# A change to a kernel

A Trainium2 kernel in Tile. Each change is traced through the code before it is run; then its result is given, and at the end why.

## The inputs

From the reference program:

~~~python
D_MODEL = 1024
BATCH = 1
SEQ = 2048
DEPTH = 1
GLA_HEADS = 4
GLA_DK = 64
GLA_DV = 128
GLA_KEY_W = GLA_HEADS * GLA_DK
GLA_VAL_W = GLA_HEADS * GLA_DV
GLA_GATE_RANK = 16
GLA_GATE_NORMALIZER = 16.0
GLA_CHUNK = 64
POOL_GROUPS = 4
POOL_WINDOWS = (2, 4, 8, 16)
POOL_W = D_MODEL // 2
POOL_GW = POOL_W // POOL_GROUPS
IN_WIDTHS = (GLA_KEY_W, GLA_KEY_W, GLA_VAL_W, GLA_VAL_W, GLA_GATE_RANK, POOL_W, D_MODEL, D_MODEL)
D_IN = sum(IN_WIDTHS)
N_GROUPS = 4
EXPERTS_PER_GROUP = 8
N_EXPERTS = N_GROUPS * EXPERTS_PER_GROUP
TOP_K_IN_GROUP = 2
D_EXPERT = 256
MOE_BLOCK = 128
NORM_EPS = 1e-6
kernel_name = "hybrid_gla_pool_hmoe_block"
_drawn_inputs = setup_inputs
def setup_inputs(seed: int = 0) -> dict:
    key = jax.random.key(seed)
    ks = jax.random.split(key, 24)
    L, D = DEPTH, D_MODEL
    nrm = lambda k, shape, s: jax.random.normal(k, shape, jnp.float32) * s
    return {
        "x": nrm(ks[0], (BATCH, SEQ, D), 1.0),
        "norm1_g": 1.0 + nrm(ks[1], (L, D), 0.05),
        "w_in": nrm(ks[2], (L, D, D_IN), D ** -0.5),
        "w_alpha_up": nrm(ks[3], (L, GLA_GATE_RANK, GLA_KEY_W), GLA_GATE_RANK ** -0.5),
        "b_alpha": nrm(ks[4], (L, GLA_KEY_W), 0.1),
        "gla_norm_g": 1.0 + nrm(ks[5], (L, GLA_VAL_W), 0.05),
        "w_gla_branch": nrm(ks[6], (L, GLA_VAL_W, D), GLA_VAL_W ** -0.5),
        "pool_w": nrm(ks[7], (L, POOL_GROUPS, POOL_GW, POOL_GW), POOL_GW ** -0.5),
        "pool_scale": 1.0 + nrm(ks[8], (L, POOL_W), 0.05),
        "w_pool_branch": nrm(ks[9], (L, POOL_W, D), POOL_W ** -0.5),
        "w_out": nrm(ks[10], (L, D, D), D ** -0.5),
        "norm2_g": 1.0 + nrm(ks[11], (L, D), 0.05),
        "w_router_group": nrm(ks[12], (L, D, N_GROUPS), D ** -0.5),
        "b_router_group": nrm(ks[13], (L, N_GROUPS), 0.01),
        "w_router_expert": nrm(ks[14], (L, N_GROUPS, D, EXPERTS_PER_GROUP), D ** -0.5),
        "b_router_expert": nrm(ks[15], (L, N_GROUPS, EXPERTS_PER_GROUP), 0.01),
        "w_exp_gate": nrm(ks[16], (L, N_EXPERTS, D, D_EXPERT), D ** -0.5),
        "w_exp_up": nrm(ks[17], (L, N_EXPERTS, D, D_EXPERT), D ** -0.5),
        "w_exp_down": nrm(ks[18], (L, N_EXPERTS, D_EXPERT, D), D_EXPERT ** -0.5),
        "norm_f_g": 1.0 + nrm(ks[19], (D,), 0.05),
    }
def setup_inputs(seed=0):
    import zlib
    import numpy as np
    out = dict(_drawn_inputs(seed))
    spreads = {}
    factors = {'b_router_group': 6.509, 'b_router_expert': 4.598}
    for name, (base, spread) in spreads.items():
        noise = np.random.default_rng([zlib.crc32(name.encode()), seed]).standard_normal(out[name].shape)
        drawn = base * np.exp(spread * noise) if base else spread * noise
        out[name] = __import__('jax').numpy.asarray(drawn.astype(out[name].dtype))
    for name, factor in factors.items():
        out[name] = (out[name] * factor).astype(out[name].dtype)
    return out
~~~

## The kernel

This version passes the check below. Parts that the changes do not touch are left out, as marked.

~~~python
from contextlib import ExitStack
import numpy as np
import concourse.bass as bass
from concourse import mybir
F32 = mybir.dt.float32
F16 = mybir.dt.float16
BF16 = mybir.dt.bfloat16
I32 = mybir.dt.int32
AF = mybir.ActivationFunctionType
OP = mybir.AluOpType
AX = mybir.AxisListType
PSUM = bass.MemoryType.PSUM
D = 1024
KT = 8
TB = 512
TT = TB // 128
NE = 32
RW = 56
CAP = 128 + RW
PW = 1024
EPS = 1e-6
WSC = 64.0
ASC = 16.0
# ... lines 24 to 40 stand in the diff
        self.pp = e(tc.tile_pool(name="pp", bufs=1, space=PSUM))
        self.mix = ExitStack()
        m = self.mix.enter_context
        self.early = ExitStack()
        self.ce = self.early.enter_context(tc.tile_pool(name="ce", bufs=1))
# ... lines 46 to 54 stand in the diff
        return self.pp.tile([128, 512], F32, name="acc", bufs=4)
    def aux(self):
        return self.pp.tile([128, 512], F32, name="aux", bufs=4)
    def auxh(self):
        return self.pp.tile([128, 1024], F16, name="auxh", tag="aux", bufs=4)
    def consts(self):
        nc, cp, A = self.nc, self.cp, self.A
        V, S, P = nc.vector, nc.scalar, nc.gpsimd
        self.g1 = self.ce.tile([128, D], F32, name="g1r")
        nc.sync.dma_start(self.g1, A["g1r"].to_broadcast([128, D]))
        V.tensor_scalar(self.g1, self.g1, ASC, None, op0=OP.mult)
        self.mhalf = cp.tile([128, 16], F32, name="mhalf")
# ... lines 67 to 69 left out
        self.ident = cp.tile([128, 128], F32, name="ident")
        V.tensor_scalar(self.ident, dif, 0.0, None, op0=OP.is_equal)
        self.identh = cp.tile([128, 128], F16, name="identh")
        V.tensor_copy(self.identh, self.ident)
    def consts2(self):
        nc, cp, A = self.nc, self.cp, self.A
        V, S, P = nc.vector, nc.scalar, nc.gpsimd
        dif = self.dif
        self.cst = cp.tile([128, 10], F32, name="cst")
        nc.sync.dma_start(self.cst, A["cst"])
        self.caus = self.ce.tile([128, 128], I32, name="caus")
        V.tensor_scalar(self.caus, dif, 0.0, None, op0=OP.is_ge)
        self.tri = self.cx.tile([128, 128], BF16, name="tri")
        V.tensor_scalar(self.tri, dif, 0.0, None, op0=OP.is_gt)
        self.onesb = cp.tile([128, 128], BF16, name="onesb")
        V.memset(self.onesb, 1.0)
        self.rmask = self.ce.tile([128, TB], BF16, name="rmask")
# ... lines 87 to 97 stand in the diff
        t1 = cp.tile([128, 16], F32, name="t1")
        P.iota(t1, pattern=[[1, 16]], base=1, channel_multiplier=0, allow_small_or_imprecise_dtypes=True)
        self.ratio = cp.tile([128, 4, 16], F32, name="ratio")
# ... lines 101 to 106 left out
        self.wau = self.ce.tile([128, 256], F32, name="wau")
        nc.sync.dma_start(self.wau, A["wau"])
        self.wa = self.small_split("wa", A["wa"], 256)
        self.pw = self.small_split("pw", A["pw"], 512)
        self.wr = self.small_split("wr", A["wr"], 288)
        self.brow = self.cx.tile([128, 36], F32, name="brow")
        nc.sync.dma_start(self.brow, A["brow"].to_broadcast([128, 36]))
        self.St = [[self.ce.tile([128, 256], F32, name=f"S{p}{i}") for i in range(2)] for p in range(2)]
# ... lines 115 to 117 left out
        self.sT = [self.ce.tile([128, 512], F32, name=f"sT{i}") for i in range(2)]
        for i in range(2):
            P.memset(self.sT[i], 0.0)
        self.halo = cp.tile([128, 4, 16], F32, name="halo")
        V.memset(self.halo, 0.0)
        self.nsc = 0
        self.route_consts()
# ... lines 125 to 173 stand in the diff
        if dma:
            for i in range(2):
                getattr(nc, self.TQ).dma_start(dst(i), hh[i], transpose=True)
            return
        for i in range(2):
            pt = self.auxh()
            for k in range(KT):
                nc.tensor.transpose(pt[:, k * 128:(k + 1) * 128], hh[i][:, k * 128:(k + 1) * 128], self.identh)
            p3 = pt.rearrange("p (k t) -> p k t", k=KT)
            if i == 0:
                nc.scalar.activation(dst(i), p3, AF.Copy)
            else:
                nc.vector.tensor_copy(dst(i), p3)
    def x_load(self, b, t):
# ... lines 188 to 201 stand in the diff
        rhs = rhs or self.hT
        n = len(rhs)
        for k in range(n):
            for i, (a, c) in enumerate(self.PASSES):
                nc.tensor.matmul(ps, w(a, k), rhs[k][:, c], start=k == 0 and i == 0, stop=k == n - 1 and i == 2)
    def chunk(self, i):
        w = self.wsplit(self.A["wm"][i])
        return lambda a, k: w[:, a, k * 128:(k + 1) * 128]
    def p1a(self):
        nc = self.nc
        hT = self.hTn
        pa = self.aux()
        seq = [(k, a, c) for k in range(KT) for a, c in self.PASSES]
        for n, (k, a, c) in enumerate(seq):
            j = n % 4
            nc.tensor.matmul(pa[32 * j:32 * j + 32, :], self.wa[a][:, k * 32:(k + 1) * 32], hT[k][:, c],
                             start=n < 4, stop=n >= len(seq) - 4, tile_position=(0, 32 * j))
        asb = self.tmp()
# ... lines 220 to 226 stand in the diff
        for p in range(2):
            z = self.aux()
            nc.tensor.matmul(z, self.wau[:, p * 128:(p + 1) * 128], asb, start=True, stop=True)
            zs.append(z)
        for p in range(2):
            z = zs[p]
            ba = self.ba[:, p:p + 1]
            e = self.tmp()
            nc.scalar.activation(e, z, AF.Abs, bias=ba)
            nc.scalar.activation(e, e, AF.Exp, scale=-1.0)
            nc.scalar.activation(e, e, AF.Ln, bias=1.0)
            la = self.tmp()
            nc.vector.tensor_scalar(la, z, ba, 0.0, op0=OP.add, op1=OP.min)
            nc.vector.tensor_tensor(la, la, e, op=OP.subtract)
# ... lines 241 to 247 stand in the diff
            s = 1.0 / 16.0
            nc.scalar.activation(E[0], d, AF.Exp, scale=s)
            nc.scalar.activation(E[1], d, AF.Exp, scale=-s)
            nc.scalar.activation(E[2], B, AF.Exp, scale=s)
            d = self.tmp()
            d3 = d.rearrange("p (s t) -> p s t", s=TT)
            nc.vector.tensor_tensor(d3, B3, B3[:, :, 127:128].to_broadcast([128, TT, 128]), op=OP.subtract)
            nc.scalar.activation(E[3], d, AF.Exp, scale=-s)
            dec = self.xe.tile([128, TT, 1], F32, name="dec", bufs=4)
            nc.vector.tensor_copy(dec, E[2].rearrange("p (s t) -> p s t", s=TT)[:, :, 127:128])
            self.E.append(E)
            self.dec.append(dec)
    def p2q(self, p):
        nc = self.nc
        E = self.E[p]
        ps = self.acc()
        self.proj(self.chunk(Q0 + p), ps)
        qs = DSC * 0.125
        nc.vector.scalar_tensor_tensor(E[0], ps, qs, E[0], op0=OP.mult, op1=OP.mult)
        nc.vector.scalar_tensor_tensor(E[2], ps, qs, E[2], op0=OP.mult, op1=OP.mult)
    def p2k(self, p):
        nc = self.nc
        E = self.E[p]
        ps = self.acc()
        self.proj(self.chunk(K0 + p), ps)
        nc.vector.scalar_tensor_tensor(E[3], ps, DSC, E[3], op0=OP.mult, op1=OP.mult)
        nc.vector.scalar_tensor_tensor(E[1], ps, DSC, E[1], op0=OP.mult, op1=OP.mult)
    def p2t(self, p):
        nc = self.nc
# ... lines 277 to 283 stand in the diff
        nc = self.nc
        for k in range(KT):
            for i, (a, c) in enumerate(self.PASSES):
                nc.tensor.matmul(ps, lhs[k][:, c, t * 128:(t + 1) * 128], w[k // 2][:, a, (k % 2) * 512:(k % 2 + 1) * 512],
                                 start=k == 0 and i == 0, stop=k == KT - 1 and i == 2)
# ... lines 289 to 305 stand in the diff
        par = self.nsc % 2
        S0 = [self.St[p][par] for p in range(2)]
        S1 = [self.St[p][1 - par] for p in range(2)]
# ... lines 309 to 311 left out
        pq = [self.aux(), self.aux()]
        for p in range(2):
            for h in range(2):
                r = slice(h * 64, (h + 1) * 64)
                nc.tensor.matmul(pq[h][:, p * 128:(p + 1) * 128], self.E[p][1][r, c], self.E[p][0][r, c], start=True,
# ... lines 317 to 327 left out
        for p in range(2):
            for h in range(2):
                r = slice(h * 64, (h + 1) * 64)
                q = slice(h * 128, (h + 1) * 128)
                nc.vector.scalar_tensor_tensor(S1[p][r, q], S0[p][r, q], self.dec[p][r, s, :],
                                               pi[r, p * 128:(p + 1) * 128], op0=OP.mult, op1=OP.add)
        return S0, sT
    def gla_b(self, s, S0, sT):
        nc = self.nc
        c = slice(s * 128, (s + 1) * 128)
        v = self.v[s]
        po = self.aux()
        for p in range(2):
            nc.tensor.matmul(po[:, p * 256:(p + 1) * 256], self.E[p][2][:, c], S0[p], start=True, stop=False)
# ... lines 342 to 365 stand in the diff
        w = 2 << g
# ... lines 367 to 373 stand in the diff
        if b == 0:
# ... lines 375 to 429 stand in the diff
        nc = self.nc
        if t == 0:
            self.L = self.x2.tile([128, TT, 36], F32, name="L", bufs=1)
        pl = self.aux()
        for k in range(KT):
            for i, (a, c) in enumerate(self.PASSES):
                nc.tensor.matmul(pl[:, :36], h2[a][:, k], self.wr[c][:, k * 36:(k + 1) * 36],
                                 start=k == 0 and i == 0, stop=k == KT - 1 and i == 2)
        nc.vector.scalar_tensor_tensor(self.L[:, t], pl[:, :36], DSC, self.brow, op0=OP.mult, op1=OP.add)
# ... lines 439 to 490 stand in the diff
        def logits(t):
            self.logits(t, h2[t])
        def mm(t, hf):
# ... lines 494 to 500 stand in the diff
            s, n = self.weights(0), self.weights(1)
            for i in (0, 1, 3, 4):
                self.split1(s, i)
# ... lines 504 to 522 stand in the diff
            logits(3)
            self.route(b, 2, 1)
            self.route(b, 3, 1)
            self.mid.close()
            self.mq = self.ctx.enter_context(self.tc.tile_pool(name="mq", bufs=1))
            self.gf = self.mq.tile([128, D], F32, name="gfr")
            self.nc.sync.dma_start(self.gf, self.A["gfr"].to_broadcast([128, D]))
# ... lines 530 to 552 stand in the diff
    def route_consts(self):
        nc, cp = self.nc, self.cp
        V, P = nc.vector, nc.gpsimd
        self.c32 = cp.tile([128, 32], F32, name="c32")
        P.iota(self.c32, pattern=[[-1, 32]], base=32, channel_multiplier=0, allow_small_or_imprecise_dtypes=True)
        self.i32 = cp.tile([128, 32], F32, name="i32")
        P.iota(self.i32, pattern=[[1, 32]], base=0, channel_multiplier=0, allow_small_or_imprecise_dtypes=True)
        self.tok1 = cp.tile([128, self.NTT], F32, name="tok1")
        P.iota(self.tok1, pattern=[[128, self.NTT]], base=1, channel_multiplier=1, allow_small_or_imprecise_dtypes=True)
        self.slot = cp.tile([128, 256], F32, name="slot")
# ... lines 563 to 585 left out
    def rt(self, shape, dt=F32):
# ... lines 587 to 593 left out
        nc.vector.tensor_reduce(m, x, axis=AX.X, op=OP.max)
        k = self.rt(shape)
        nc.vector.tensor_tensor(k, x, m.to_broadcast(shape), op=OP.is_equal)
        nc.vector.tensor_tensor(k, k, cnt[:, None, :].to_broadcast(shape), op=OP.mult)
        m2 = self.rt(shape[:2] + [1])
        nc.vector.tensor_reduce(m2, k, axis=AX.X, op=OP.max)
        oh = self.rt(shape)
        nc.vector.tensor_tensor(oh, k, m2.to_broadcast(shape), op=OP.is_equal)
        return oh, m
    def route(self, b, t0=0, TT=TT):
        nc = self.nc
        V, S = nc.vector, nc.scalar
        L = self.L[:, t0:t0 + TT]
# ... lines 607 to 618 left out
        V.tensor_tensor(ohb, oh1, oh2, op=OP.add)
# ... lines 620 to 635 left out
        V.tensor_tensor(d, gl, gm.to_broadcast([128, TT, 4]), op=OP.subtract)
        e, f = self.rt([128, TT, 4]), self.rt([128, TT, 4])
        S.activation(e, d, AF.Sigmoid)
        S.activation(f, d, AF.Sigmoid, scale=-1.0)
        V.reciprocal(f, f)
        V.tensor_tensor(e, e, f, op=OP.mult)
        pg = self.rt([128, TT, 1])
        V.tensor_reduce(pg, e, axis=AX.X, op=OP.add)
        V.reciprocal(pg, pg)
        dl = self.rt([128, TT, 1])
        V.tensor_tensor(dl, m1, m2, op=OP.subtract)
        w2 = self.rt([128, TT, 2])
        S.activation(w2[:, :, 0:1], dl, AF.Sigmoid)
        self.end = [S.activation(w2[:, :, 1:2], dl, AF.Sigmoid, scale=-1.0).ins]
        V.tensor_tensor(fld[:, :, :, 1], w2, pg.to_broadcast([128, TT, 2]), op=OP.mult)
        sg = self.rt([128, TT, 1])
        V.tensor_tensor(sg, ex[:, :, 0:1], ex[:, :, 1:2], op=OP.is_lt)
        V.tensor_scalar(sg, sg, 2.0, -1.0, op0=OP.mult, op1=OP.add)
        V.tensor_tensor(fld[:, :, 0, 0:1], self.tok1[:, tb, None], sg, op=OP.mult)
        V.tensor_scalar(fld[:, :, 1, 0:1], fld[:, :, 0, 0:1], -1.0, None, op0=OP.mult)
        for i, oh in enumerate((oh1, oh2)):
            q = self.rt([128, TT, 32])
            V.tensor_tensor(q, oh, pr3, op=OP.mult)
# ... lines 659 to 665 stand in the diff
                Ak = self.x2.tile([128, 256], F32, name="Ak", bufs=2)
                V.tensor_scalar(Ak, self.slot, rk[:, t, i:i + 1], None, op0=OP.is_equal)
                st, sp = t == 0 and i == 0, t == TT - 1 and i == 1
                nc.tensor.matmul(pm[:, :64], Ak[:, :128], Bk[:, t].rearrange("p f e -> p (f e)"), start=st, stop=sp)
                for h in range(2):
                    rhs = Bk[:, t].rearrange("p f (c h e) -> p (f c) h e", h=2, e=8)[:, :, h]
                    nc.tensor.matmul(pe[h][:64, :32], Ak[:, 128 + 64 * h:192 + 64 * h], rhs, start=st, stop=sp)
        for T, p in ((self.Tm, pm[:, :64]), (self.Tr[0], pe[0][:64, :32]), (self.Tr[1], pe[1][:64, :32])):
            T2 = T.rearrange("p f e -> p (f e)")
            V.tensor_tensor(T2, T2, p, op=OP.add)
    def tables(self):
        mp, V = self.mp, self.nc.vector
# ... lines 678 to 690 left out
        V.tensor_scalar(t, self.tab[1][3], 2.0, None, op0=OP.mult)
# ... lines 692 to 694 left out
    def spill(self):
        nc, mp = self.nc, self.mp
        V = nc.vector
        T = lambda name, sh=[32], dt=F32: mp.tile([128] + sh, dt, name="s" + name)
        pc = self.aux()
# ... lines 700 to 714 left out
        V.tensor_tensor_scan(self.ct, one, self.nt, 0.0, op0=OP.mult, op1=OP.add)
# ... lines 716 to 723 left out
        for _, _, l, _ in self.tab:
# ... lines 725 to 727 left out
        V = self.nc.vector
# ... lines 729 to 743 left out
    def moe(self):
        tc = self.tc
        self.mp = self.ctx.enter_context(tc.tile_pool(name="mp", bufs=1))
# ... lines 747 to 761 left out
        E = mybir.EngineType
# ... lines 763 to 774 left out
    DM, TQ = (False, True, True, 2), "sync"
# ... lines 776 to 781 left out
    def load(self, src, down):
        f = self.mq.tile([128, PW], F32, name="msd", bufs=self.BSD) if down else self.mw.tile([128, PW], F32, name="mst", bufs=self.BST)
        self.nc.sync.dma_start(f, src)
        return f
# ... lines 786 to 794 left out
    def split(self, s):
        for i in self.ORDER:
            self.split1(s, i)
# ... lines 798 to 807 left out
    def rows(self, s, i):
        P = s["P"]
        ii, w, l, _ = self.tab[i == 2]
        c = P // 2 + P % 2 * 8 if i == 2 else s["e"][i]
        dst, ix = (self.out.rearrange("n (h c) -> (n h) c", h=2), self.half) if i == 2 else (self.out, ii)
# ... lines 813 to 821 left out
    def mo_x(self, s, i):
        nc, mp, P, H = self.nc, self.mp, s["P"], s["H"][i]
# ... lines 824 to 826 left out
        if i < 2:
            for a in range(2):
                pt = self.auxh()
# ... lines 830 to 851 left out
    def base(self, s, i):
        P = s["P"]
# ... lines 854 to 874 left out
        for o, ps in ((0, pg), (1, pu)):
# ... lines 876 to 882 left out
    def mo_act(self, s, h):
        nc, mp = self.nc, self.mp
        pg, pu = s["ps"][h]
        sg = mp.tile([128, 2 * CAP], F32, name="sg", bufs=2)
        nc.scalar.activation(sg, pg, AF.Sigmoid, scale=DSC)
        nc.vector.scalar_tensor_tensor(sg, pg, DSC, sg, op0=OP.mult, op1=OP.mult)
# ... lines 889 to 900 left out
    def mo_out(self, s, i, x, w):
        nc = self.nc
        for hf in range(2):
# ... lines 904 to 908 left out
            xh = x[:, hf * 512:(hf + 1) * 512]
# ... lines 910 to 912 left out
        ps = self.acc()
# ... lines 914 to 920 left out
        nc.vector.scalar_tensor_tensor(x, ps, w, x, op0=OP.mult, op1=OP.add)
    def finish(self, s, i):
        nc = self.nc
        x, o, _, l, nl = s["X"][i]
# ... lines 925 to 934 left out
        P = s["P"]
# ... lines 936 to 953 left out
    def overflow(self):
        nc, tc = self.nc, self.tc
        V = nc.vector
# ... lines 957 to 960 left out
        with tc.For_i(0, n):
# ... lines 962 to 985 left out
            pt = self.aux()
# ... lines 987 to 992 left out
            ii, w, _, _ = self.columns(tb, "o", mp)
# ... lines 994 to 1003 left out
            for a in range(2):
                pt = self.auxh()
# ... lines 1006 to 1014 left out
            V.tensor_scalar(self.it, self.it, 1.0, None, op0=OP.add)
        n = nc.values_load(self.tot[0:1, 1:2], min_val=0, max_val=nt, skip_runtime_bounds_check_because="0 or all tiles")
        with tc.For_i(0, n) as t:
            x = self.mxs[0]
            rows = self.out[bass.ds(t * 128, 128)]
            nc.sync.dma_start(x, rows)
            y, r = self.rstd(x)
            V.scalar_tensor_tensor(y, x, r, self.gf, op0=OP.mult, op1=OP.mult)
            nc.sync.dma_start(rows, y)
def hybrid(tc, A, out, NTOK=2048, cap=CAP, dbg=None):
    nc = tc.nc
# ... lines 1026 to 1036 stand in the diff
        tail = []
        for b in range(m.NB):
            tail = m.block(b, tail)
        m.mix.close()
        m.moe()
def layout(i):
    f = lambda a: np.asarray(a)
    w_in = f(i["w_in"])[0]
    def chan(w):
# ... lines 1046 to 1055 stand in the diff
    up = np.concatenate([up, np.zeros_like(up)] * 4, axis=0)
    col = lambda x: x.reshape(-1, 128).T
    wr = np.concatenate([f(i["w_router_group"])[0], f(i["w_router_expert"])[0].transpose(1, 0, 2).reshape(D, 32)], axis=1)
    we = np.concatenate([f(i["w_exp_gate"])[0].reshape(NE, 8, 128, 256).transpose(0, 2, 1, 3).reshape(NE, 128, 2048),
                         f(i["w_exp_up"])[0].reshape(NE, 8, 128, 256).transpose(0, 2, 1, 3).reshape(NE, 128, 2048),
                         f(i["w_exp_down"])[0].reshape(NE, 2, 128, 1024).transpose(0, 2, 1, 3).reshape(NE, 128, 2048)],
# ... lines 1062 to 1069 stand in the diff
        "wr": wr.reshape(8, 128, 36).transpose(1, 0, 2).reshape(128, 288),
        "brow": np.concatenate([f(i["b_router_group"])[0].ravel(), f(i["b_router_expert"])[0].ravel()])[None],
        "cst": np.concatenate([col(f(i["gla_norm_g"])[0]), col(f(i["pool_scale"])[0]),
                               col(f(i["b_alpha"])[0])], axis=1),
# ... lines 1074 to 1078 left out
    return {k: np.ascontiguousarray(v) for k, v in A.items()}
# ... lines 1080 to 1091 left out
~~~

## The check

Each version is built for the chip and then run in the instruction-level simulator with its race detector on. The run must end, and the outputs must be finite and agree with the reference within bounds. A version can fail by a data race, a semaphore race, a deadlock, NaN or inf, wrong values, a read of memory that it has not written, or a refusal by the build. The simulator fills memory that was never written with NaN and refuses most reads of bytes that still belong to an earlier tile. Tile gives a tile its slot at its first write; tiles of one tag take their slots in the order in which the code first writes them, while other ready work may be reordered; a deadlock over slots is found when the kernel is built. The race detector takes semaphore waits and drains, with what follows from them, as order. Queue order serves between TensorE's matmuls and transposes, except in the row-tile case below; on another engine it does not order a compute instruction's write after an earlier compute instruction's read, whatever the distance. It also counts as data races, when nothing orders them, two engines on one PSUM bank and 32-partition quadrant, reads included; two matmuls from different row tiles of one tiling mode into one bank and quadrant; and two Pool instructions in which different Q7 cores both read or both write the same 16 partitions, the cores being counted from each operand's start partition. A wait on an engine's compute instruction covers its earlier compute instructions. Most reads of SBUF or PSUM bytes last written under another tensor's name are refused, padding included.

## Change 1, to the kernel above

~~~diff
--- before.py
+++ after.py
@@ -24,17 +24,18 @@
 DSC = 1.0 / (WSC * ASC)
 BIG = 1.0e30
 OOB = 16384.0
-Q0, K0, U0, GG0, GP0, BR0, NCH = 0, 2, 4, 8, 16, 24, 32
-V0, R0, O0, NMV = 0, 4, 8, 16
+Q0, K0, U0 = 0, 2, 4
+V0, R0, GG0, GP0, O0, BG0, BP0 = 0, 4, 8, 16, 24, 32, 36
 class Mixer:
     def __init__(self, ctx, tc, A, NTOK, cap, out):
         self.ctx, self.tc, self.nc, self.A = ctx, tc, tc.nc, A
         self.NTOK, self.NB, self.cap, self.out = NTOK, NTOK // TB, cap, out
         self.NTT = NTOK // 128
         self.pools()
-        self.xl = [self.x_load(0, 0)]
+        self.xl = {0: self.x_load(0, 0)}
         self.consts()
-        self.xl += [self.x_load(0, t) for t in range(1, TT)]
+        for t in (2, 1, 3):
+            self.xl[t] = self.x_load(0, t)
     def pools(self):
         tc, e = self.tc, self.ctx.enter_context
         self.cp = e(tc.tile_pool(name="cp", bufs=1))
@@ -46,9 +47,7 @@
         self.xe = self.early.enter_context(tc.tile_pool(name="xe", bufs=1))
         self.cx = m(tc.tile_pool(name="cx", bufs=1, side="right"))
         self.x2 = m(tc.tile_pool(name="x2", bufs=1, side="right"))
-        self.xp = m(tc.tile_pool(name="xp", bufs=1, side="right"))
         self.mid = ExitStack()
-        self.vr = self.mid.enter_context(tc.tile_pool(name="vr", bufs=1, side="right"))
         self.wp = self.mid.enter_context(tc.tile_pool(name="wp", bufs=1, side="right"))
         self.H = tc.dram_tile([self.NTOK, 2, D], F16, name="h2d")
     def acc(self):
@@ -87,11 +86,12 @@
         V.memset(self.rmask, 1.0)
         for s in range(TT):
             V.memset(self.rmask[:, s * 128:s * 128 + 1], 0.0)
-        self.gg = cp.tile([128, 4], F32, name="gg")
-        V.tensor_scalar(self.gg, self.cst[:, 0:4], ASC, None, op0=OP.mult)
         self.ps = cp.tile([128, 4], F32, name="ps")
         V.tensor_scalar(self.ps, self.cst[:, 4:8], DSC * ASC, None, op0=OP.mult)
         self.ba = self.cst[:, 8:10]
+        self.ggr = self.ce.tile([128, 512], F32, name="ggr")
+        nc.sync.dma_start(self.ggr, A["ggr"].to_broadcast([128, 512]))
+        V.tensor_scalar(self.ggr, self.ggr, ASC, None, op0=OP.mult)
         self.g2 = self.cx.tile([128, D], F32, name="g2r")
         nc.sync.dma_start(self.g2, A["g2r"].to_broadcast([128, D]))
         V.tensor_scalar(self.g2, self.g2, ASC, None, op0=OP.mult)
@@ -125,49 +125,53 @@
     def small_split(self, name, src, n):
         nc = self.nc
         cx = self.cx if name == "wr" else self.ce
-        f = self.wp.tile([128, 1024], F32, name="wst", bufs=3)
+        f = self.wp.tile([128, 1024], F32, name="wst", bufs=self.NST)
         nc.sync.dma_start(f[:, :n], src)
         h = cx.tile([128, n], F16, name=name + "h")
         l = cx.tile([128, n], F16, name=name + "l")
         nc.scalar.activation(h, f[:, :n], AF.Copy, scale=WSC)
         nc.vector.scalar_tensor_tensor(l, f[:, :n], WSC, h, op0=OP.mult, op1=OP.subtract)
         return h, l
+    def stage(self, src):
+        f = self.wp.tile([128, 1024], F32, name="wst", bufs=self.NST)
+        self.nc.sync.dma_start(f, src)
+        return f
     def wsplit(self, src):
-        nc = self.nc
-        f = self.wp.tile([128, 1024], F32, name="wst", bufs=3)
-        nc.sync.dma_start(f, src)
-        w = self.wp.tile([128, 2, 1024], F16, name="wh", bufs=9)
+        return self.halves(self.stage(src))
+    def halves(self, f):
+        nc = self.nc
+        w = self.wp.tile([128, 2, 1024], F16, name="wh", bufs=self.NWH)
         nc.scalar.activation(w[:, 0], f, AF.Copy, scale=WSC)
         nc.vector.scalar_tensor_tensor(w[:, 1], f, WSC, w[:, 0], op0=OP.mult, op1=OP.subtract)
         return w
-    def tmp(self):
-        return self.x2.tile([128, TB], F32, name="tmp", bufs=5)
+    def et(self, shape=(128, TB), dt=F32):
+        return self.xe.tile(list(shape), dt, name="et", bufs=self.NET)
+    def bt(self, shape=(128, TB), dt=F32):
+        return self.x2.tile(list(shape), dt, name="bt", bufs=self.NBT)
+    tmp = bt
+    NST, NWH, NET, NBT = 7, 7, 20, 18
     def rms(self, ss, n, cnt):
         nc = self.nc
         r = self.x2.tile([128, 16], F32, name="rms", bufs=6)
         nc.vector.tensor_scalar(r[:, :n], ss, 1.0 / cnt, EPS, op0=OP.mult, op1=OP.add)
         nc.gpsimd.tensor_tensor(r[:, :n], r[:, :n], self.mhalf[:, :n], op=OP.pow)
         return r
-    def transposed_pair(self, dst, src_tiles, cols, gain):
-        nc = self.nc
-        pt = self.aux()
-        for i, x in enumerate(src_tiles):
-            nc.tensor.transpose(pt[:, i * 128:(i + 1) * 128], x[:, cols], self.ident)
-        nc.scalar.activation(dst[:, 0], pt, AF.Copy, scale=gain)
-        nc.vector.scalar_tensor_tensor(dst[:, 1], pt, gain, dst[:, 0], op0=OP.mult, op1=OP.subtract)
     def normed(self, x, g, store=None, quick=False):
         nc = self.nc
-        j = self.x2.tile([128, D], F16, name="junk", tag="tmp", bufs=5)
+        j = self.bt([128, D], F16)
         s = self.x2.tile([128, 1], F32, name="nss", bufs=4)
         nc.scalar.activation(j, x, AF.Square, accum_out=s)
         r = self.rms(s, 1, D)
         nc.vector.scalar_tensor_tensor(x, x, r[:, 0:1], g, op0=OP.mult, op1=OP.mult)
-        hh = [self.x2.tile([128, D], F16, name="hh", bufs=5) for _ in range(2)]
-        nc.scalar.activation(hh[0], x, AF.Copy)
-        (nc.vector if quick else nc.gpsimd).tensor_tensor(hh[1], x, hh[0], op=OP.subtract)
+        hh = self.hilo(x, nc.vector if quick else nc.gpsimd)
         if store is not None:
             for i in range(2):
                 nc.gpsimd.dma_start(store[:, i, :], hh[i])
+        return hh
+    def hilo(self, x, eng):
+        hh = [self.bt([128, D], F16) for _ in range(2)]
+        self.nc.scalar.activation(hh[0], x, AF.Copy)
+        eng.tensor_tensor(hh[1], x, hh[0], op=OP.subtract)
         return hh
     def turn(self, hh, dst, dma):
         nc = self.nc
@@ -188,14 +192,95 @@
         x = self.x2.tile([128, D], F32, name="x", bufs=4)
         self.nc.sync.dma_start(x, self.A["x"][b * TB + t * 128:b * TB + (t + 1) * 128, :])
         return x
-    def p0_norm(self, b, t):
-        return self.normed(self.xl[t] if b == 0 else self.x_load(b, t), self.g1)
-    def p0_turn(self, t, hh, dma=True):
-        if t == 0:
+    def p0_norm(self, b, i, eng=None):
+        xs = [self.xl[t] if b == 0 else self.x_load(b, t) for t in (i, i + 2)]
+        hh = [self.normed(x, self.g1) for x in xs]
+        x0, x2 = xs
+        n = D // 2
+        e = self.nc.gpsimd if eng is None else eng
+        e.tensor_tensor(x2[:, n:], x2[:, :n], x2[:, n:], op=OP.add)
+        e.tensor_tensor(x2[:, :n], x0[:, :n], x2[:, :n], op=OP.subtract)
+        e.tensor_tensor(x0[:, :n], x2[:, n:], x0[:, :n], op=OP.subtract)
+        e.tensor_tensor(x0[:, n:], x0[:, n:], x0[:, :n], op=OP.subtract)
+        return hh + [self.hilo(x, self.nc.vector) for x in xs]
+    def p0_turn(self, i, hh, dma=True):
+        if i == 0:
             H = self.xe.tile([128, 2, KT, TB], F16, name="hT", bufs=1)
-            self.hTn, self.Hn = [H[:, :, k, :] for k in range(KT)], H
-        H = self.Hn
-        self.turn(hh, lambda i: H[:, i, :, t * 128:(t + 1) * 128], dma)
+            HS = self.xe.tile([128, 2, 2, 2, KT, 128], F16, name="hS", bufs=1)
+            self.hTn, self.Hn, self.HSn = [H[:, :, k, :] for k in range(KT)], H, HS
+        H, HS = self.Hn, self.HSn
+        for j, t in enumerate((i, i + 2)):
+            self.turn(hh[j], lambda a: H[:, a, :, t * 128:(t + 1) * 128], dma)
+        for j in range(2):
+            self.turn(hh[2 + j], lambda a: HS[:, i, j, a], True)
+    def sevens(self, H, HS):
+        raw = lambda t2, k2: lambda i, a, k: H[:, a, k2 * 4 + k, (2 * t2 + i) * 128:(2 * t2 + i + 1) * 128]
+        sm = lambda j, k2: lambda i, a, k: HS[:, i, j, a, k2 * 4 + k]
+        return {"A11": raw(0, 0), "A12": raw(0, 1), "A22": raw(1, 1), "S2": sm(0, 0), "S4": sm(0, 1), "S3": sm(1, 0), "S1": sm(1, 1)}
+    def seven(self, L, n1, n2, new, post, fill=()):
+        nc = self.nc
+        I = range(2)
+        fill = list(fill)
+        def product(name, w, ps, start=True, stop=True):
+            if fill:
+                fill.pop(0)()
+            for i in I:
+                for k in range(4):
+                    for m, (a, c) in enumerate(self.PASSES):
+                        nc.tensor.matmul(ps[i], L[name](i, c, k), w[k // 2][:, a, (k % 2) * 512:(k % 2 + 1) * 512],
+                                         start=start and k == 0 and m == 0, stop=stop and k == 3 and m == 2)
+        def load(n, k2):
+            return [self.stage(self.A["wv"][n + 2 * k2 + j]) for j in I]
+        def split(f):
+            return [self.halves(x) for x in f]
+        def less(out, x, y):
+            for o, p, q in zip(out, x, y):
+                self.LE(nc).tensor_tensor(o, p, q, op=OP.subtract)
+        def add(o, ps, x):
+            for i in I:
+                nc.vector.scalar_tensor_tensor(o[i], ps[i], DSC, x[i], op0=OP.mult, op1=OP.add)
+        c11, c12, c21, c22 = ([None] * 2 for _ in range(4))
+        b11 = load(n1, 0)
+        p = [self.aux() for _ in I]
+        product("A11", split(b11), p)
+        for i in I:
+            c11[i] = new()
+            nc.scalar.activation(c11[i], p[i], AF.Copy, scale=DSC)
+        b12 = load(n2, 0)
+        less(b11, b12, b11)
+        q = [self.acc() for _ in I]
+        product("S1", split(b11), q, stop=False)
+        for i in I:
+            c22[i] = new()
+        add(c22, q, c11)
+        b22 = load(n2, 1)
+        less(b12, b22, b12)
+        s = [self.acc() for _ in I]
+        product("S3", split(b12), s, stop=False)
+        add(c22, s, c22)
+        product("S4", split(b22), q, start=False)
+        less(b22, b22, b11)
+        p = [self.aux() for _ in I]
+        product("S2", split(b22), p)
+        for i in I:
+            c21[i], c12[i] = new(), new()
+        add(c21, p, c11)
+        add(c22, p, c22)
+        add(c12, q, c21)
+        for i in I:
+            post(i, 1, c12[i])
+            post(i + 2, 1, c22[i])
+        b21 = load(n1, 1)
+        p = [self.aux() for _ in I]
+        product("A12", split(b21), p)
+        add(c11, p, c11)
+        less(b21, b21, b22)
+        product("A22", split(b21), s, start=False)
+        add(c21, s, c21)
+        for i in I:
+            post(i, 0, c11[i])
+            post(i + 2, 0, c21[i])
+    LE = staticmethod(lambda nc: nc.gpsimd)
     PASSES = ((0, 0), (0, 1), (1, 0))
     def proj(self, w, ps, rhs=None):
         nc = self.nc
@@ -220,7 +305,7 @@
         nc.scalar.activation(asb, pa, AF.Copy, scale=DSC)
         self.asb = asb
     def p1b(self):
-        nc, xp = self.nc, self.xp
+        nc = self.nc
         asb = self.asb
         self.E, self.dec = [], []
         zs = []
@@ -241,7 +326,7 @@
             B = self.tmp()
             nc.vector.tensor_tensor_scan(B, self.rmask, la, 0.0, op0=OP.mult, op1=OP.add)
             B3 = B.rearrange("p (s t) -> p s t", s=TT)
-            E = [self.xe.tile([128, TB], F32, name="E", bufs=8) for _ in range(4)]
+            E = [self.et() for _ in range(4)]
             d = self.tmp()
             d3 = d.rearrange("p (s t) -> p s t", s=TT)
             nc.vector.tensor_tensor(d3, B3, B3[:, :, 63:64].to_broadcast([128, TT, 128]), op=OP.subtract)
@@ -277,7 +362,7 @@
         pt = self.aux()
         for s in range(TT):
             nc.tensor.transpose(pt[:, s * 128:(s + 1) * 128], self.E[p][3][:, s * 128:(s + 1) * 128], self.ident)
-        ke = self.xe.tile([128, TB], F32, name="kend", bufs=2)
+        ke = self.et()
         nc.scalar.activation(ke, pt, AF.Copy)
         self.kend[p] = ke
     def tokmajor(self, lhs, w, t, ps):
@@ -289,17 +374,25 @@
     def p3v(self, t, w):
         ps = self.acc()
         self.tokmajor(self.hT, w, t, ps)
-        v = self.vr.tile([128, 512], F32, name="v", tag="vr", bufs=8)
+        v = self.v[t] = self.et()
         self.nc.scalar.activation(v, ps, AF.Copy, scale=DSC)
-        self.v.append(v)
     def p3r(self, t, w):
-        nc = self.nc
         ps = self.acc()
         self.tokmajor(self.hT, w, t, ps)
-        r = self.vr.tile([128, 512], F32, name="r", tag="vr", bufs=8)
-        nc.scalar.activation(r, ps, AF.Sigmoid, scale=DSC)
-        nc.vector.scalar_tensor_tensor(r, ps, DSC, r, op0=OP.mult, op1=OP.mult)
-        self.rs.append(r)
+        r = self.rs[t] = self.et()
+        self.nc.scalar.activation(r, ps, AF.Sigmoid, scale=DSC)
+        self.nc.vector.scalar_tensor_tensor(r, ps, DSC, r, op0=OP.mult, op1=OP.mult)
+    def p3(self, fill):
+        nc = self.nc
+        def post(t, n, x):
+            if n == 0:
+                self.v[t] = x
+                return
+            g = self.tmp()
+            nc.scalar.activation(g, x, AF.Sigmoid)
+            nc.gpsimd.tensor_tensor(x, x, g, op=OP.mult)
+            self.rs[t] = x
+        self.seven(self.L7, V0, R0, self.et, post, fill)
     def gla_a(self, s):
         nc = self.nc
         c = slice(s * 128, (s + 1) * 128)
@@ -342,24 +435,30 @@
             for h in (2 * p, 2 * p + 1):
                 nc.tensor.matmul(po[:, h * 128:(h + 1) * 128], sT[:, h * 128:(h + 1) * 128],
                                  v[:, h * 128:(h + 1) * 128], start=False, stop=h % 2 == 1)
-        j = self.x2.tile([128, 512], F16, name="junk2", tag="tmp", bufs=5)
+        j = self.tmp([128, 512], F16)
         ss = self.xe.tile([128, 4], F32, name="oss", bufs=3)
         for h in range(4):
             nc.scalar.activation(j[:, h * 128:(h + 1) * 128], po[:, h * 128:(h + 1) * 128], AF.Square,
                                  accum_out=ss[:, h:h + 1])
-        nc.vector.tensor_tensor(self.rs[s], self.rs[s], po, op=OP.mult)
+        o = self.rs[s]
+        nc.vector.tensor_tensor(o, o, po, op=OP.mult)
         r = self.rms(ss, 4, 128)
-        o3 = self.rs[s].rearrange("p (h c) -> p h c", h=4)
-        nc.vector.tensor_tensor(o3, o3, r[:, :4, None].to_broadcast([128, 4, 128]), op=OP.mult)
-    def gla_t(self, h):
-        o = self.xp.tile([128, 2, TB], F16, name="om", bufs=8)
-        self.transposed_pair(o, self.rs, slice(h * 128, (h + 1) * 128), self.gg[:, h:h + 1])
-        self.oT.append(o)
+        for h in range(4):
+            n = slice(h * 128, (h + 1) * 128)
+            nc.vector.scalar_tensor_tensor(o[:, n], o[:, n], r[:, h:h + 1], self.ggr[:, n], op0=OP.mult, op1=OP.mult)
+        self.oT.append(self.turned(o))
+    def turned(self, x):
+        nc = self.nc
+        hl, o = self.bt([128, 2, 512], F16), self.bt([128, 8, 128], F16)
+        nc.scalar.activation(hl[:, 0], x, AF.Copy)
+        nc.gpsimd.tensor_tensor(hl[:, 1], x, hl[:, 0], op=OP.subtract)
+        getattr(nc, self.TQ).dma_start(o, hl.rearrange("p a c -> p (a c)"), transpose=True)
+        return o
     def pool_u(self, b, g):
-        nc, xp = self.nc, self.xp
+        nc = self.nc
         ps = self.acc()
         self.proj(self.chunk(U0 + g), ps)
-        u = self.xe.tile([128, 16 + TB], F32, name="u", bufs=2)
+        u = self.et([128, 16 + TB])
         nc.vector.tensor_copy(u[:, 0:16], self.halo[:, g])
         nc.scalar.activation(u[:, 16:], ps, AF.Copy, scale=DSC)
         nc.vector.tensor_copy(self.halo[:, g], u[:, TB:])
@@ -367,7 +466,7 @@
         a, sh, lo = u, 1, 17 - w
         while sh < w:
             lo += sh
-            n = self.xe.tile([128, 16 + TB], F32, name="us", bufs=2)
+            n = self.et([128, 16 + TB])
             nc.gpsimd.tensor_tensor(n[:, lo:], a[:, lo:], a[:, lo - sh:16 + TB - sh], op=OP.add)
             a, sh = n, sh * 2
         assert lo == 16
@@ -375,55 +474,59 @@
             nc.vector.tensor_tensor(a[:, 16:32], a[:, 16:32], self.ratio[:, g], op=OP.mult)
         pd = self.tmp()
         nc.vector.scalar_tensor_tensor(pd, a[:, 16:], 1.0 / w, u[:, 16:], op0=OP.mult, op1=OP.subtract)
-        pc = self.x2.tile([128, 2, TB], F16, name="pc", bufs=1)
+        pc = self.bt([128, 2, TB], F16)
         nc.scalar.activation(pc[:, 0], pd, AF.Copy, scale=ASC)
         nc.vector.scalar_tensor_tensor(pc[:, 1], pd, ASC, pc[:, 0], op0=OP.mult, op1=OP.subtract)
         return pc
     def pool_w(self, g, pc):
-        nc, xp = self.nc, self.xp
+        nc = self.nc
         ps = self.aux()
         self.proj(lambda a, k: self.pw[a][:, g * 128:(g + 1) * 128], ps, [pc])
-        m = xp.tile([128, 2, TB], F16, name="om", bufs=8)
+        m = self.bt([128, 2, TB], F16)
         sc = self.ps[:, g:g + 1]
         nc.scalar.activation(m[:, 0], ps, AF.Copy, scale=sc)
         nc.vector.scalar_tensor_tensor(m[:, 1], ps, sc, m[:, 0], op0=OP.mult, op1=OP.subtract)
         self.mixT.append(m)
-    def gate(self, j):
-        nc, xp = self.nc, self.xp
-        s1, s2 = self.tmp(), self.tmp()
-        for s, c0 in ((s2, GP0), (s1, GG0)):
-            ps = self.acc()
-            self.proj(self.chunk(c0 + j), ps)
-            nc.scalar.activation(s, ps, AF.Sigmoid, scale=DSC)
-        return s1, s2
-    def gate_y(self, j, s1, s2):
-        nc, xp = self.nc, self.xp
-        w = self.chunk(BR0 + j)
-        yp = self.acc()
-        self.proj(lambda a, k: w(a, k + 4), yp, self.mixT)
-        nc.vector.scalar_tensor_tensor(s2, yp, DSC * ASC, s2, op0=OP.mult, op1=OP.mult)
-        yg = self.acc()
-        self.proj(w, yg, self.oT)
-        nc.vector.scalar_tensor_tensor(s1, yg, DSC * ASC, s1, op0=OP.mult, op1=OP.mult)
-        nc.gpsimd.tensor_tensor(s1, s1, s2, op=OP.add)
-        m = self.vr.tile([128, 2, TB], F16, name="mT", tag="vr", bufs=KT)
-        nc.scalar.activation(m[:, 0], s1, AF.Copy)
-        nc.gpsimd.tensor_tensor(m[:, 1], s1, m[:, 0], op=OP.subtract)
-        self.mT.append(m)
+    def gates(self, c):
+        s = {}
+        def post(t, n, x):
+            self.nc.scalar.activation(x, x, AF.Sigmoid)
+            s[t, n] = x
+        self.seven(self.L7, GG0 + 4 * c, GP0 + 4 * c, self.et, post)
+        return s
+    def merge(self, c, s):
+        nc = self.nc
+        for n, w0 in ((1, BP0), (0, BG0)):
+            w = [self.wsplit(self.A["wv"][w0 + 2 * c + j]) for j in range(2)]
+            for t in range(TT):
+                ps = self.acc()
+                for k in range(4):
+                    for i, (a, b) in enumerate(self.PASSES):
+                        lhs = self.oT[t][:, 4 * b + k] if n == 0 else self.mixT[k][:, b, t * 128:(t + 1) * 128]
+                        nc.tensor.matmul(ps, lhs, w[k // 2][:, a, (k % 2) * 512:(k % 2 + 1) * 512],
+                                         start=k == 0 and i == 0, stop=k == 3 and i == 2)
+                x = s[t, n]
+                nc.vector.scalar_tensor_tensor(x, ps, DSC * ASC, x, op0=OP.mult, op1=OP.mult)
+                if n == 0:
+                    nc.gpsimd.tensor_tensor(x, x, s[t, 1], op=OP.add)
+                    self.mT[t].append(self.turned(x))
     def out_mm(self, b, t, hf, w):
         nc = self.nc
         if hf == 0:
-            self.xo = self.x_load(b, t)
+            self.xo[t] = self.x_load(b, t)
         ps = self.acc()
-        self.tokmajor(self.mT, w[hf], t, ps)
-        xh = self.xo[:, hf * 512:(hf + 1) * 512]
+        for k in range(KT):
+            for i, (a, c) in enumerate(self.PASSES):
+                nc.tensor.matmul(ps, self.mT[t][k // 4][:, 4 * c + k % 4], w[k // 2][:, a, (k % 2) * 512:(k % 2 + 1) * 512],
+                                 start=k == 0 and i == 0, stop=k == KT - 1 and i == 2)
+        xh = self.xo[t][:, hf * 512:(hf + 1) * 512]
         nc.vector.scalar_tensor_tensor(xh, ps, DSC, xh, op0=OP.mult, op1=OP.add)
     def out_norm(self, b, t, quick=False):
         rows = slice(b * TB + t * 128, b * TB + (t + 1) * 128)
-        self.nc.gpsimd.dma_start(self.out[rows, :], self.xo)
-        return self.normed(self.xo, self.g2, self.H[rows], quick)
+        self.nc.gpsimd.dma_start(self.out[rows, :], self.xo[t])
+        return self.normed(self.xo[t], self.g2, self.H[rows], quick)
     def out_turn(self, hh, dma):
-        h2 = [self.xp.tile([128, KT, 128], F16, name="h2T", tag="om", bufs=8) for _ in range(2)]
+        h2 = [self.bt([128, KT, 128], F16) for _ in range(2)]
         self.turn(hh, lambda i: h2[i], dma)
         return h2
     def logits(self, t, h2):
@@ -439,52 +542,42 @@
     def block(self, b, tail):
         last = b + 1 == self.NB
         tail = tail + [lambda: None] * (4 - len(tail))
-        self.hT = self.hTn
+        self.hT, self.L7 = self.hTn, self.sevens(self.Hn, self.HSn)
         self.kend = [None, None]
-        self.rs, self.oT, self.mixT, self.mT = [], [], [], []
+        self.oT, self.mixT, self.mT, self.xo = [], [], [[] for _ in range(TT)], {}
         if b:
-            self.v = []
+            self.v, self.rs = {}, {}
+            self.p3([lambda: None] + tail)
         self.p2q(0)
-        tail[0]()
         self.p2k(0)
-        tail[1]()
         self.p2q(1)
         self.p2t(0)
-        tail[2]()
         self.p2k(1)
-        tail[3]()
-        if b:
-            wv = [self.wsplit(self.A["wv"][V0 + j]) for j in range(4)]
-            self.p3v(0, wv)
+        if b == 0:
+            wr = [self.wsplit(self.A["wv"][R0 + j]) for j in range(4)]
+            self.p3r(0, wr)
             self.p2t(1)
             for t in range(1, TT):
-                self.p3v(t, wv)
-        wr = [self.wsplit(self.A["wv"][R0 + j]) for j in range(4)]
-        if b == 0:
-            self.p3r(0, wr)
+                self.p3r(t, wr)
+        else:
             self.p2t(1)
+        pc = None
         for t in range(TT):
             g = self.gla_a(t)
-            if t or b:
-                self.p3r(t, wr)
+            pn = self.pool_u(b, t)
+            if t:
+                self.pool_w(t - 1, pc)
+            pc = pn
             self.gla_b(t, *g)
-        pc = self.pool_u(b, 0)
-        for g in range(1, 4):
-            pn = self.pool_u(b, g)
-            self.pool_w(g - 1, pc)
-            self.gla_t(g - 1)
-            pc = pn
-        self.gla_t(3)
+        sg = self.gates(0)
+        self.pool_w(3, pc)
+        self.merge(0, sg)
+        sg = self.gates(1)
+        self.merge(1, sg)
         nx = {}
-        for j in range(KT):
-            if j == KT - 2 and not last:
-                for t in range(2):
-                    nx[t] = self.p0_norm(b + 1, t)
-            sg = self.gate(j)
-            if j == 0:
-                self.pool_w(3, pc)
-            self.gate_y(j, *sg)
-        wo = [[self.wsplit(self.A["wv"][O0 + 4 * hf + j]) for j in range(4)] for hf in range(2)]
+        if not last:
+            nx[0] = self.p0_norm(b + 1, 0)
+            self.p0_turn(0, nx[0], self.DM[1])
         hh, h2 = {}, {}
         def turn(t):
             h2[t] = self.out_turn(hh[t], self.DM[2] and not (last and t >= self.DM[3]))
@@ -494,7 +587,9 @@
             self.out_mm(b, t, hf, wo)
             if hf:
                 hh[t] = self.out_norm(b, t, last and t >= self.QT)
+        wo = [self.wsplit(self.A["wv"][O0 + j]) for j in range(4)]
         mm(0, 0)
+        mm(1, 0)
         if last:
             self.early.close()
             self.mw = self.ctx.enter_context(self.tc.tile_pool(name="mw", bufs=1))
@@ -504,19 +599,20 @@
             for i in (0, 1, 3, 4):
                 self.fetch(n, i)
             self.first = [s, n]
+        mm(2, 0)
+        mm(3, 0)
+        wo = [self.wsplit(self.A["wv"][O0 + 4 + j]) for j in range(4)]
+        if last:
             mm(0, 1)
-            mm(1, 0)
             mm(1, 1)
             turn(0)
-            mm(2, 0)
+            mm(2, 1)
             logits(0)
             self.route(b, 0, 1)
-            mm(2, 1)
             turn(1)
-            mm(3, 0)
+            mm(3, 1)
             logits(1)
             self.route(b, 1, 1)
-            mm(3, 1)
             turn(2)
             logits(2)
             turn(3)
@@ -530,23 +626,16 @@
             for i in (2, 5):
                 self.fetch(s, i)
             return None
+        nx[1] = self.p0_norm(b + 1, 1)
+        self.p0_turn(1, nx[1], self.DM[1])
         mm(0, 1)
-        for t in range(2):
-            self.p0_turn(t, nx[t], self.DM[1])
-        for t in range(2, 4):
-            nx[t] = self.p0_norm(b + 1, t)
-        mm(1, 0)
         mm(1, 1)
-        for t in range(2, 4):
-            self.p0_turn(t, nx[t], self.DM[1])
         self.p1a()
         turn(0)
-        mm(2, 0)
         mm(2, 1)
         self.p1b()
         turn(1)
         logits(0)
-        mm(3, 0)
         mm(3, 1)
         logits(1)
         return [lambda: turn(2), lambda: (logits(2), turn(3)), lambda: logits(3), lambda: self.route(b)]
@@ -659,7 +748,7 @@
             V.tensor_reduce(rk[:, :, i:i + 1], q, axis=AX.X, op=OP.add)
         pm, pe = self.aux(), [self.aux(), self.aux()]
         for i, oh in enumerate((oh1, oh2)):
-            Bk = self.x2.tile([128, TT, 2, 32], F32, name="Bk", tag="tmp", bufs=5)
+            Bk = self.bt([128, TT, 2, 32])
             for f in range(2):
                 V.tensor_tensor(Bk[:, :, f], oh, fld[:, :, i, f:f + 1].to_broadcast([128, TT, 32]), op=OP.mult)
             for t in range(TT):
@@ -1026,11 +1115,12 @@
     with ExitStack() as ctx:
         m = Mixer(ctx, tc, A, NTOK, cap, out)
         wv = [m.wsplit(A["wv"][V0 + j]) for j in range(4)]
-        m.v = []
-        for t in range(TT):
-            m.p0_turn(t, m.p0_norm(0, t), m.DM[0])
+        m.v, m.rs = {}, {}
+        for i in range(2):
+            m.p0_turn(i, m.p0_norm(0, i, nc.vector), m.DM[0])
             m.hT = m.hTn
-            m.p3v(t, wv)
+            for t in (i, i + 2):
+                m.p3v(t, wv)
         m.consts2()
         m.p1a()
         m.p1b()
@@ -1046,10 +1136,11 @@
         k, n = w.shape[0] // 128, w.shape[1] // 128
         return np.ascontiguousarray(w.reshape(k, 128, n, 128).transpose(2, 1, 0, 3).reshape(n, 128, k * 128))
     def mov(w):
-        return w.reshape(4, 2, 128, 512).transpose(0, 2, 1, 3).reshape(4, 128, 1024)
+        return w.reshape(-1, 2, 128, 512).transpose(0, 2, 1, 3).reshape(-1, 128, 1024)
+    def cols(w):
+        return [mov(w[:, c:c + 512]) for c in range(0, w.shape[1], 512)]
     o = np.cumsum([0, 256, 256, 512, 512, 16, 512, 1024, 1024])
     q, k, v, r, a, u, gg, gp = (w_in[:, o[n]:o[n + 1]] for n in range(8))
-    br = np.concatenate([chan(f(i["w_gla_branch"])[0]), chan(f(i["w_pool_branch"])[0])], axis=2)
     wo = f(i["w_out"])[0]
     wa = np.concatenate([a, np.zeros_like(a)], axis=1)
     up = f(i["w_alpha_up"])[0]
@@ -1062,8 +1153,10 @@
                         axis=2)
     A = {
         "x": f(i["x"])[0],
-        "wm": np.concatenate([chan(q), chan(k), chan(u), chan(gg), chan(gp), br]),
-        "wv": np.concatenate([mov(v), mov(r), mov(wo[:, :512]), mov(wo[:, 512:])]),
+        "wm": np.concatenate([chan(q), chan(k), chan(u)]),
+        "wv": np.concatenate(cols(v) + cols(r) + cols(gg) + cols(gp) + cols(wo) + cols(f(i["w_gla_branch"])[0])
+                             + cols(f(i["w_pool_branch"])[0])),
+        "ggr": f(i["gla_norm_g"])[0][None],
         "wa": wa.reshape(8, 128, 32).transpose(1, 0, 2).reshape(128, 256),
         "wau": up,
         "pw": f(i["pool_w"])[0].transpose(1, 0, 2).reshape(128, 512),
~~~

### Trace

1. The hunks, in the diff's order:
   - Constants: `wv` now also holds the gates, output and branches. `xl` becomes a dict, loaded in order 0, 2, 1, 3.
   - Pools: `xp` and `vr` go. `ggr` replaces `gg`.
   - Tags: `wst` 3→7, `wh` 9→7, new `et` (20) in `xe`, new `bt` (18) in `x2`. `tmp`, `hh`, `om`, `pc`, `junk` and `Bk` move onto `bt`; `E`, `kend`, `v`, `r`, `u` and `us` move onto `et`.
   - `p0_norm`/`p0_turn` work on tile pairs (i, i+2) and add the tile `hS`. `sevens`/`seven` do seven-product multiplication.
   - `gla_b` applies its gain by token and transposes by DMA. `gates`/`merge` replace `gate`/`gate_y`.
   - `out_mm` keeps `xo[t]` per tile. `block` is reordered; `hybrid` and `layout` follow.

2. Algebra of `seven`. In `p0_norm`, `x2[n:]` = A21+A22 = S1, `x2[:n]` = A11−A21 = S3, `x0[:n]` = S1−A11 = S2, `x0[n:]` = A12−S2 = S4. HS slot j=0 holds S2|S4 and j=1 holds S3|S1, which is what `sm(0,0)`, `sm(0,1)`, `sm(1,0)`, `sm(1,1)` name. On the weight side b11 becomes B12−B11, b12 becomes B22−B12, b22 becomes B22−T1 = T2, and b21 becomes B21−T2 = −T4. Then c22 = P1+P5+P7+P6, c12 = (P5+P3)+(P1+P6), c21 = P1+P6+(P7−P4), c11 = P1+P2. All four are the right blocks.

3. PSUM in `seven`. `q` and `s` take the 4 `acc` banks, `p` two of the 4 `aux` banks. `q` is read by `add(c22, q, c11)` between P5 and the `start=False` product with S4. The Trainium skill's PSUM page allows a synchronised read of a partial sum inside a group, and Tile orders the engines on a bank. The fills use only `aux`; route's tiles fit because a fill runs before its product's first write. Each bank has one group, so no start clears another's bits. `[lambda: None] + tail` has 5 entries for 7 products, so none is dropped.

4. Slots of `wst` and `wh`. b11, b12 and b22 hold 6 of 7 `wst`; b21's first tile takes the seventh, its second can take the slot of a b12, last read by `split(b12)` earlier in the code. `wh` needs 2 per product and 4 for a `wo` half. The second `wo` comes after `mm(3, 0)`, the last reader of the first. Both close.

5. Slots of `et` in block 0. E 8, kend 2, v 4 and r 4 make 18. `pool_u(b, 0)` with w=2 needs u and one sum: 20. At t=1, w=4 needs three, but `v[0]` and `rs[0]` were released by `gla_b(0)`. This fits.

6. `hT`/`hS`, bufs=1. The new pair is first written at `p0_turn(0, nx[0], ...)`, after `gates(1)`, the last reader of the old pair. This closes. All DMA transposes go out on `TQ = "sync"`, one stream.

7. Space. Printed terms: `xe` 75,232 (`et` 20×2112 = 42,240, `hT` and `hS` 16,384 each, dec and oss 224); `ce` 19,968; `wp` 57,344; `x2` at least 56,384 (`bt` 36,864, `x` 16,384, Ak 2,048, L 576, small ones); `cx` about 5,664. That is 214,592 before `cp` and the `rt` tiles. The Trainium skill's SBUF page gives 224 KiB active, about 208 KiB (212,992) after the descriptor scratch, so a refusal is possible. How much the builder here reserves is not printed, and the `rt` depth is left out, so the refusal stays a rival finding.

8. Slots of tag `x`. `x_load` still says `name="x", bufs=4`. Trace the end of block 0 (not last):
   - `nx[0] = self.p0_norm(b + 1, 0)` loads two x tiles. They are released after its `hilo` calls, all earlier in the code. Fine.
   - `mm(0,0)`, `mm(1,0)`, `mm(2,0)`, `mm(3,0)` each run `self.xo[t] = self.x_load(b, t)`. Four tiles are now live and all 4 slots are used.
   - Each `xo[t]` is still needed by `mm(t, 1)`, which adds the second half, and by `out_norm(b, t)`, which stores and normalises it.
   - Next in the code, before `mm(0, 1)`, stands `nx[1] = self.p0_norm(b + 1, 1)`: two more x tiles, the fifth and sixth.
   
   Question: can the scheduler run `mm(0, 1)` and `out_norm(0)` ahead, so that `xo[0]` frees its slot?

9. The matmuls of `mm(0, 1)` and the addition into `xo[0]` depend on `wo`, `mT` and `acc`, not on `nx[1]`, so they may go ahead. `out_norm(0)` then calls `normed`, whose `j = self.bt([128, D], F16)` is written by the Square activation that reads `xo[0]`. Tag `bt` is first written in code order. `p0_norm(b+1, 1)` comes earlier and its `normed` also writes a `bt` tile `j`, by the Square of its own x tile. That Square needs the x load, which needs a slot of tag `x`.

10. The ring: the fifth x load waits for `xo[0]` to be released. `xo[0]` is released only after `normed` of `out_norm(0)`, whose first `bt` write must follow the first `bt` write of `p0_norm(b+1, 1)`. That write waits for the fifth x load. Free `bt` slots do not help, since the order of first writes holds it. The other `xo` tiles are no way out: `xo[1]`, `xo[2]` and `xo[3]` need the same kind of `bt` write, still later. No other tile holds an x slot. The old block had the last use of each `xo` before the next x load, so it had no such ring.

11. Remaining places. The last block returns before `nx[1]`, so only blocks 0 to 2 meet this; block 0 suffices. `turned` turns 1,024 fp16 columns into [128, 8, 128], indexed `4*b + k`, matching hi then lo. `merge` takes n=1 before n=0, so `s[t, 1]` already holds the pool branch's product when added. `ggr` is loaded and scaled in `consts2`, before block 0. In `layout`, gg's two column blocks sit at 16 and 20, gp's at 24 and 28, the output's at 32−8 = 24?

12. Correcting the last count: each 512-column block of a 1024-row weight is 4 entries. v is 0–3, r 4–7, gg 8–15, gp 16–23, wo 24–31, the gla branch 32–35, the pool branch 36–39. These match `GG0, GP0, O0, BG0, BP0 = 8, 16, 24, 32, 36`.

13. Weighing: the slot ring of steps 8–10 is there on every schedule that keeps the code order of first writes within a tag, and it is found when the kernel is built. The space refusal rests on an unseen reserve. The forecast is a deadlock over the slots of `x` and `bt`.

Verdict before the run: it deadlocks (chance of passing: 8 in 100).

### Result

The version was refused by the build.

~~~text
ValueError: Not enough space for pool "wp" with 56 kb per partition, max_allocated=0 in MemoryType.SB. There was 45.5625 kb per partition left
  Pool allocated at kernel.py:51
  line 1182, in kernel: hybrid(tc, aps, out)
  line 1115, in hybrid: with ExitStack() as ctx:
~~~

## Trying a fix

Step 7 names this refusal: pool "wp", 14 tiles of 4,096 bytes, asks 56 kb where 45.5625 kb are left. Three tiles must go, within the needs counted in step 4: six "wst", four "wh". Steps 8 to 10's ring over "x" needs its order mended too.

~~~diff
--- before.py
+++ after.py
@@ -150,5 +150,5 @@
         return self.x2.tile(list(shape), dt, name="bt", bufs=self.NBT)
     tmp = bt
-    NST, NWH, NET, NBT = 7, 7, 20, 18
+    NST, NWH, NET, NBT = 6, 5, 20, 18
     def rms(self, ss, n, cnt):
         nc = self.nc
@@ -627,8 +627,8 @@
                 self.fetch(s, i)
             return None
+        mm(0, 1)
+        mm(1, 1)
         nx[1] = self.p0_norm(b + 1, 1)
         self.p0_turn(1, nx[1], self.DM[1])
-        mm(0, 1)
-        mm(1, 1)
         self.p1a()
         turn(0)
~~~

Pool "wp" becomes 44 kb, leaving 1.5625 kb. Six "wst" hold b11, b12 and b22; five "wh" hold a half of wo. After mm(1, 1), xo[0] and xo[1] are released in code order, so the two new x tiles find slots, and "bt" peaks near 16 of 18. The later pools "mw" and "mq" meet a smaller right side than before the change. Left-out lines and numerical bounds remain the risk. Chance of passing: 82 in 100.

The patched version stopped with an error in the simulator.

~~~text
RuntimeError: Attempt to read from psum tensor acc_1250 but that data is in the middle of an accumulation group. 
~~~

### A second try, on top of the first

Both first faults are gone: the version builds and reaches the simulator. A fault they hid now shows, and step 3 had passed it. In `seven`, S1 writes `q` with `stop=False`, then `add(c22, q, c11)` reads that acc bank on Vector before S4 closes the group. The message refuses just such a read. S3 leaves `s` open in the same way, read by `add(c22, s, c22)` and closed only by A22. The repair here closes each group before its reads. Reopening a closed bank with `start=False` would rest on more of the simulator's bookkeeping, so every product gets a group of its own and the sums are kept in the four output tiles: c12 and c22 both begin as P1+P5, c21 begins as P1+P7, and P3, P6 and the last product are added afterwards.

~~~diff
--- before.py
+++ after.py
@@ -250,22 +250,26 @@
         less(b11, b12, b11)
         q = [self.acc() for _ in I]
-        product("S1", split(b11), q, stop=False)
+        product("S1", split(b11), q)
         for i in I:
-            c22[i] = new()
+            c22[i], c12[i] = new(), new()
         add(c22, q, c11)
+        add(c12, q, c11)
         b22 = load(n2, 1)
         less(b12, b22, b12)
         s = [self.acc() for _ in I]
-        product("S3", split(b12), s, stop=False)
+        product("S3", split(b12), s)
+        for i in I:
+            c21[i] = new()
         add(c22, s, c22)
-        product("S4", split(b22), q, start=False)
+        add(c21, s, c11)
+        q = [self.acc() for _ in I]
+        product("S4", split(b22), q)
+        add(c12, q, c12)
         less(b22, b22, b11)
         p = [self.aux() for _ in I]
         product("S2", split(b22), p)
-        for i in I:
-            c21[i], c12[i] = new(), new()
-        add(c21, p, c11)
+        add(c21, p, c21)
         add(c22, p, c22)
-        add(c12, q, c21)
+        add(c12, p, c12)
         for i in I:
             post(i, 1, c12[i])
@@ -276,5 +280,6 @@
         add(c11, p, c11)
         less(b21, b21, b22)
-        product("A22", split(b21), s, start=False)
+        s = [self.acc() for _ in I]
+        product("A22", split(b21), s)
         add(c21, s, c21)
         for i in I:
~~~

No bank is read inside an open group in seven now. The sums come out as c12 = P1+P5+P3+P6, c22 = P1+P5+P7+P6 and c21 = P1+P7+P6-P4, as in step 2. Still eight "et" tiles come from one call, and each later acc pair follows reads earlier in the code, so four banks suffice. The space is unchanged. What remains is a fault that this stop hid, or values beyond the bounds, in code that has not yet run. Chance of passing: 83 in 100.

The patched version passed the check.

The build and the checked run pass. The patched version was not run on a chip. The patch gives up running two sums in PSUM (P5+P3, P7−P4), adding Vector sums, and the early `p0_norm(b + 1, 1)`. "Three tiles must go" is false: `et` and `bt` could also give room. "Both first faults are gone" says too much: no run showed the ring, and its reordering was never tested alone.

## Why change 1 failed

The build's rule is that a pool must fit in what is left per partition, whatever the schedule. The earlier kernel had `wst` 3 and `wh` 9 (48 KiB), no `hS` and no `ggr`. Its temporaries, `xp` and `vr` included, took 84,224 bytes against 79,104 in `et` and `bt` in the change. That saving of 5,120 bytes did not pay for 8,192 more in `wp`, 16,384 for `hS` and 2,048 for `ggr`.

The second fault is a rule of the simulator: it refuses a read of PSUM data while its accumulation group is open. The Trainium skill's PSUM page says that the hardware allows such a read when it is synchronised. So the second try meets the check's rule, and by that page it mends no fault that a chip would meet. The earlier projections closed each group with `stop` before their `acc` bank was read, which protected them.

On a chip. The build refuses this version, so no program exists and nothing reaches a chip.

The trace in hindsight. Step 7 did the decisive sum and then would not use it. It printed "214,592 before `cp` and the `rt` tiles" against about 208 KiB, already over by about 1,700 bytes, yet concluded "a refusal is possible". It doubted whether the builder reserves the 16 KiB scratch that it had itself subtracted. The message fits that limit: with about 208 KiB, the other pools hold about 162.

Step 13 then ranked the ring of steps 8 to 10 first. That ring was not run, since the build stopped earlier. By the slot rule it is likely real. The patched version lacks it, since `p0_norm(b + 1, 1)` now follows `mm(1, 1)`, when `xo[0]` and `xo[1]` have had their last use.

Step 3 took the hardware's permission to read a partial sum as the check's, and the first patched run refused such a read. Three slips had no bearing on the verdict. Step 1 lists the output weights as new in `wv`, where the earlier kernel already had them. Step 5 leaves out that both `E[p][3]` tiles are released after `p2t`, so its count of 20 is too high. Step 11 misplaced the offsets in `wv`, which step 12 corrected.

To carry over. When a change raises `bufs` counts and adds tiles, add up in bytes the printed tiles of all pools that are open at once, against the 208 KiB the SBUF page leaves. If the printed terms alone exceed it, forecast the refusal ahead of any fault that depends on scheduling. Then ask of each PSUM read whether its group is closed: the check may refuse what the hardware allows.
